# A change to a kernel

A Trainium2 kernel in raw Bass. Each change is traced through the code before it is run; then its result is given, and at the end why.

## The inputs

From the reference program:

~~~python
D_MODEL = 1024
BATCH = 1
SEQ = 1024
DEPTH = 1
N_META = 16
CHUNK = 128
Q_BLOCK = 128
PAD = CHUNK - N_META
D_SSD = 2 * D_MODEL
SSD_HEAD_DIM = 64
H_SSD = D_SSD // SSD_HEAD_DIM
SSD_GROUPS = 4
D_STATE = 128
CONV_K = 4
CONV_DIM = D_SSD + 2 * SSD_GROUPS * D_STATE
H_ATT = 16
ATT_HEAD_DIM = 64
D_ATT = H_ATT * ATT_HEAD_DIM
N_COLS = D_SSD + CONV_DIM + H_SSD + D_ATT + 3 * D_ATT + H_ATT + 2 * D_MODEL
EPS = 1e-6
PLE_DIM = 256
HEAD_DIM = 64
DIFF_HEADS = 4
DIFF_QK = 2 * HEAD_DIM
DIFF_V = 2 * HEAD_DIM
DIFF_WIDTH = DIFF_HEADS * DIFF_V
DIL_HEADS = 8
DIL_WIDTH = DIL_HEADS * HEAD_DIM
DIL_PATTERNS = ((128, 1), (512, 4), (2048, 16))
MIX_WIDTH = DIFF_WIDTH + DIL_WIDTH
NORM_EPS = 1e-6
MASK_VALUE = -1e30
IN_SPLIT_SIZES = (
    DIFF_HEADS * DIFF_QK,
    DIFF_HEADS * DIFF_QK,
    DIFF_WIDTH,
    DIL_WIDTH,
    DIL_WIDTH,
    DIL_WIDTH,
    MIX_WIDTH,
)
IN_WIDTH = sum(IN_SPLIT_SIZES)
_drawn_inputs = setup_inputs
def setup_inputs(seed=0):
    out = dict(first_inputs(seed))
    for name, value in second_inputs(seed + 1).items():
        if name != "x":
            out[name + "_2"] = value
    return out
def setup_inputs(seed=0):
    import zlib
    import numpy as np
    out = dict(_drawn_inputs(seed))
    spreads = {}
    factors = {'mix_norm_g_2': 6.635,
     'diff_q_norm_g_2': 8.0,
     'diff_k_norm_g_2': 8.0,
     'lambda_q1_2': 6.07,
     'lambda_k1_2': 4.399,
     'lambda_k2_2': 3.909,
     'diff_sub_norm_g_2': 8.0,
     'dil_q_norm_g_2': 8.0,
     'dil_k_norm_g_2': 8.0,
     'ple_norm_g_2': 8.0}
    for name, (base, spread) in spreads.items():
        noise = np.random.default_rng([zlib.crc32(name.encode()), seed]).standard_normal(out[name].shape)
        drawn = base * np.exp(spread * noise) if base else spread * noise
        out[name] = __import__('jax').numpy.asarray(drawn.astype(out[name].dtype))
    for name, factor in factors.items():
        out[name] = (out[name] * factor).astype(out[name].dtype)
    return out
~~~

## The kernel

This version passes the check below. Parts that the changes do not touch are left out, as marked.

~~~python
import concourse.bass as bass
from concourse import mybir
from contextlib import ExitStack
import math
F32 = mybir.dt.float32
F32R = mybir.dt.float32r
BF16 = mybir.dt.bfloat16
ALU = mybir.AluOpType
ACT = mybir.ActivationFunctionType
P = 128
D = 1024
T = 1024
META = 16
L = META + T
KT = D // P
# ... lines 16 to 66 left out
class Weights:
    def __init__(self, nc, ctx, src):
        self.nc, self.src, self.base = nc, src, -2
        self.raw = ctx.enter_context(nc.sbuf_tensor("w_raw", [P, 2, KT, P], F32))
        self.hi = ctx.enter_context(nc.sbuf_tensor("w_hi", [P, 2, KT, P], F32R))
        self.lo = ctx.enter_context(nc.sbuf_tensor("w_lo", [P, 2, KT, P], F32R))
# ... lines 73 to 77 left out
        self.ready = s("split")
# ... lines 79 to 82 left out
    def load(self, eng, i, per, n, row=None):
        m = i * per + (self.base + n + 2)
        eng.wait_ge(self.raw_free, m + 1)
        src = self.src[bass.ds(m if row is None else row, 1)].rearrange("a p k -> (a p) k")
        eng.dma_start(self.raw[:, n % 2].rearrange("p k n -> p (k n)"), src).then_inc(self.loaded[n % 2], 16)
    def split(self, eng, i, per, n):
        m = i * per + (self.base + n + 2)
        r = n % 2
        eng.wait_ge(self.loaded[r], i * (8 * per) + 8 * (self.base + n - r + 2) + 16)
        eng.wait_ge(self.used, m + 1)
        eng.sem_inc(self.turns, 1)
        self.nc.gpsimd.tensor_scalar(self.hi[:, r], self.raw[:, r], 1.0, 1.0, ALU.mult, ALU.mult).then_inc(self.hi_done, 1)
        eng.wait_ge(self.hi_done, m + 1)
        self.nc.gpsimd.tensor_tensor(self.lo[:, r], self.raw[:, r], self.hi[:, r].bitcast(F32),
                                     ALU.subtract).then_inc(self.ready, 1)
        eng.wait_ge(self.ready, m + 1)
        eng.sem_inc(self.raw_free, 1)
# ... lines 100 to 104 left out
def lead_phase(nc, K, xT, gain, u_hi, u_lo):
    NCH = CH + 1
    with ExitStack() as ctx:
        sb = lambda n, sh, dt=F32: ctx.enter_context(nc.sbuf_tensor("x_" + n, sh, dt))
        xt = sb("tok", [P, NCH, D])
        squares, un = sb("squares", [P, D]), sb("un", [P, 2, KT, P])
# ... lines 111 to 114 left out
        turned, copied, squared, rooted, inverted, diag_ok, spread, scaled, hi_ok, lo_ok = (s(n) for n in
# ... lines 116 to 140 left out
        def _(pe):
# ... lines 142 to 146 left out
            def first_projection(j, chunks):
                K.W.wait(pe, 0, 0, 2)
                pe.wait_ge(lo_ok, chunks)
# ... lines 150 to 169 left out
        def _(act):
            def high(c):
                act.wait_ge(scaled, c + 1)
                nc.scalar.activation(u_hi[:, :, cols_of(c)], un[:, c % 2, :, 0:size(c)], ACT.Copy).then_inc(hi_ok, 1)
            act.wait_ge(set_ok, 1)
            for c in range(NCH):
# ... lines 176 to 180 left out
                nc.scalar.activation(total[0:n, c:c + 1], total[0:n, c:c + 1], ACT.Sqrt, scale=1.0 / D, bias=K.eps[0:n, 0:1]).then_inc(rooted, 1)
# ... lines 182 to 187 left out
        def _(dve):
            def low(c):
                dve.wait_ge(hi_ok, c + 1)
                nc.vector.tensor_tensor(u_lo[:, :, cols_of(c)], un[:, c % 2, :, 0:size(c)], u_hi[:, :, cols_of(c)].bitcast(F32),
                                        ALU.subtract).then_inc(lo_ok, 1)
# ... lines 193 to 195 left out
            for c in range(NCH):
# ... lines 197 to 206 left out
                least(dve, lo_ok, c - 1)
# ... lines 208 to 213 left out
        def _(pool):
# ... lines 215 to 219 left out
            pool.wait_ge(hi_ok, 3)
            K.W.split(pool, 0, 0, 0)
def ssd_phase(nc, K, u_hi, u_lo, sm):
    NCH, NP = CH + 1, 6 * 3
    with ExitStack() as ctx:
        sb = lambda n, sh, dt=F32: ctx.enter_context(nc.sbuf_tensor(n, sh, dt))
        W = K.W
# ... lines 227 to 304 left out
        def _(pool):
# ... lines 306 to 309 left out
            W.split(pool, 0, 0, -1)
            for g in range(GROUPS):
                for n in range(6):
                    W.split(pool, g, 10, n)
                if g == 0:
                    pool.wait_ge(sm_ok, 1)
                for c in range(8):
# ... lines 317 to 322 left out
                    if c % 2 == 1:
                        W.split(pool, g, 10, 6 + c // 2)
            for i in range(EARLY - 2):
                W.split(pool, GROUPS - 1, 10, 10 + i)
        @block.tensor
        def _(pe):
# ... lines 329 to 373 left out
            def one(g, more):
# ... lines 375 to 424 left out
                def outputs(c):
# ... lines 426 to 430 left out
                    for f in range(4):
                        at = lambda j: ps[64 * j:64 * j + 64, 512 * y_bank(c) + P * f:512 * y_bank(c) + P * (f + 1)]
                        for j in range(2):
                            r = 2 * f + j
                            nc.tensor.matmul(at(j), state[:, (c - 1) % 2, 64 * r:64 * (r + 1)], cd[:, c % 3, r], start=True, stop=False)
                        for j in range(2):
                            r = 2 * f + j
                            last = nc.tensor.matmul(at(j), xdt[:, c % 2, 64 * r:64 * (r + 1)], seg[:, c % 3, r], start=False, stop=True)
# ... lines 439 to 460 left out
                for i in range(2):
# ... lines 462 to 464 left out
                    elif i == 1:
# ... lines 466 to 477 left out
        def _(act):
# ... lines 479 to 492 left out
            def one(g, more):
# ... lines 494 to 501 left out
                def exps(d):
# ... lines 503 to 506 left out
                    elif more:
# ... lines 508 to 516 left out
                for t in range(1, 6):
# ... lines 518 to 520 left out
                    elif t == 1:
# ... lines 522 to 525 left out
                    elif t == 3:
# ... lines 527 to 531 left out
                    elif t == 4:
# ... lines 533 to 599 left out
        def _(dve):
# ... lines 601 to 658 left out
            for g in range(GROUPS):
# ... lines 660 to 737 left out
                for c in range(NCH):
# ... lines 739 to 746 left out
                    elif c + 2 <= 8:
# ... lines 748 to 770 left out
def ssd_out_phase(nc, K, u_hi, u_lo, res, late):
    NY = 16
    with ExitStack() as ctx:
        sb = lambda n, sh, dt=F32: ctx.enter_context(nc.sbuf_tensor(n, sh, dt))
        W = K.W
# ... lines 776 to 779 left out
        hi_ok, lo_ok, done, copied, stored = s("hi"), s("lo"), s("done"), s("copied"), K.pssd_st
# ... lines 781 to 793 left out
        def _(pool):
            for n in (-2, -1):
                W.split(pool, 0, NY, n)
            for h in range(2):
                for n in range(NY - h):
                    W.split(pool, h, NY, n)
        @block.tensor
        def _(pe):
# ... lines 802 to 804 left out
            for h in range(2):
                for f in range(8):
                    pe.wait_ge(copied, h * 8 + f + 1)
                    for p in range(2):
                        W.wait(pe, h, NY, 2 * f + p)
                        for k in range(KT):
                            if f == 0:
                                pe.wait_ge(lo_ok, h * NY + 8 * p + k + 1)
# ... lines 813 to 816 left out
        def _(act):
            act.sem_inc(copied, 4)
            def fetch(h, q):
                if h == 1:
                    act.wait_ge(lo_ok, 4 * q + 4)
                act.dma_start(yraw[:, 4 * q:4 * q + 4], y_src[h, q]).then_inc(y_in[q], 16)
            def split(h, k):
                act.wait_ge(y_in[k // 4], 16 * h + 16)
                nc.scalar.activation(y_hi[:, k], yraw[:, k], ACT.Copy).then_inc(hi_ok, 1)
# ... lines 826 to 848 left out
            for k in range(8):
                split(0, k)
            late_gate(1)
            for k in range(8, NY):
                split(0, k)
# ... lines 854 to 859 left out
            for k in range(8):
                split(1, k)
            finish(0, 7)
            for k in range(8, NY):
                split(1, k)
# ... lines 865 to 868 left out
        def _(dve):
            for k in range(2 * NY):
                dve.wait_ge(hi_ok, k + 1)
                nc.vector.tensor_tensor(y_lo[:, k % NY], yraw[:, k % NY], y_hi[:, k % NY].bitcast(F32), ALU.subtract).then_inc(lo_ok, 1)
# ... lines 873 to 880 left out
def fox_phase(nc, K, u_hi, u_lo, fm):
# ... lines 882 to 904 left out
    parts = lambda us: [(u, k) for u in us for k in range(KT)]
    head, rest = parts(lows), parts([Z0, Z1, V0, V1, V2])
# ... lines 907 to 914 left out
    with ExitStack() as ctx:
        sb = lambda n, sh, dt=F32: ctx.enter_context(nc.sbuf_tensor(n, sh, dt))
        W = K.W
# ... lines 918 to 940 left out
        ST, MX, OB, FB = 0, 1024, 2048, 3072
# ... lines 942 to 979 left out
        def _(pool):
            W.split(pool, 0, 4, -1)
            for h in range(PAIRS):
                for n in range(4):
                    W.split(pool, h, 4, n)
# ... lines 985 to 991 left out
        def _(pe):
# ... lines 993 to 1048 left out
            def maxima(g, r, x):
# ... lines 1050 to 1057 left out
                for i, a, e, o in pieces[x]:
                    d0, d1 = max(a, META + P * i), min(e, META + P * (i + 1))
                    at = lambda j, c: MX + 512 * j + o + c - a
                    for j in range(2):
                        last = nc.tensor.matmul(ps[:, at(j, a):at(j, e)], q_hi[64 * j:64 * j + 64, r, P * i:P * i + P],
                                                k_hi[64 * j:64 * j + 64, r, a:e], start=True, stop=(d0 >= d1))
                    if d0 < d1:
                        for m in range(2):
                            for j in range(2):
                                last = nc.tensor.matmul(ps[:, at(j, d0):at(j, d1)], K.halfid[64 * j:64 * j + 64, m, :],
# ... lines 1068 to 1095 left out
            def one(p, r, more, after):
                for x in range(NU):
                    if x + 1 < NU:
                        scores(p, r, x + 1)
                    elif more:
# ... lines 1101 to 1145 left out
        def _(act):
# ... lines 1147 to 1190 left out
            def step(p, r, x, more):
# ... lines 1192 to 1195 left out
                elif more:
# ... lines 1197 to 1336 left out
def merge_phase(nc, K, u_hi, u_lo, fm, h_hi, h_lo):
    with ExitStack() as ctx:
        sb = lambda n, sh, dt=F32: ctx.enter_context(nc.sbuf_tensor(n, sh, dt))
        W = K.W
# ... lines 1341 to 1346 left out
        y_in, hi_ok, lo_ok, p_in = [s(f"yin{k}") for k in range(4)], s("hi"), s("lo"), [s("pin0"), s("pin1")]
# ... lines 1348 to 1376 left out
        def _(pool):
            for n in range(3 * KT - EARLY + 1):
                W.split(pool, 0, 0, n)
        @block.tensor
        def _(pe):
            for f in range(KT):
                for n in range(3) if f < FULL else [2]:
# ... lines 1384 to 1387 left out
                    else:
# ... lines 1389 to 1391 left out
                        if f == 0:
                            pe.wait_ge(lo_ok, KT)
# ... lines 1394 to 1412 left out
        def _(act):
# ... lines 1414 to 1422 left out
            for k in range(KT):
# ... lines 1424 to 1426 left out
                nc.scalar.activation(y_hi[:, k], raw[:, k % 4], ACT.Copy).then_inc(hi_ok, 1)
                if 1 <= k <= 4:
                    act.wait_ge(lo_ok, k)
# ... lines 1430 to 1432 left out
            for f in range(KT):
# ... lines 1434 to 1447 left out
                if f == KT - 2:
                    act.wait_ge(lo_ok, KT)
# ... lines 1450 to 1468 left out
        def _(dve):
# ... lines 1470 to 1474 left out
            for k in range(KT):
                if k == 4:
                    dve.wait_ge(lo_ok, 4)
                    dve.wait_ge(last_ok, 2)
                    nc.vector.tensor_tensor(raw[:, 3, 512:T], num, zT, ALU.mult).then_inc(last_ok, 1)
                dve.wait_ge(hi_ok, k + 1)
                nc.vector.tensor_tensor(y_lo[:, k], raw[:, k % 4], y_hi[:, k].bitcast(F32), ALU.subtract).then_inc(lo_ok, 1)
# ... lines 1482 to 1506 left out
def post_phase(nc, K, a_hi, a_lo, o1, x1, row_of):
# ... lines 1508 to 1513 left out
    with ExitStack() as ctx:
        sb = lambda n, sh, dt=F32: ctx.enter_context(nc.sbuf_tensor("o_" + n, sh, dt))
        W = K.W
# ... lines 1517 to 1524 left out
        hi_ok, lo_ok, unit, copied, squared, summed = (s(n) for n in ["hi", "lo", "unit", "copied", "squared", "summed"])
# ... lines 1526 to 1554 left out
        def _(pool):
            for n in range(1, UNITS):
                W.split(pool, 0, 0, n)
        @block.tensor
        def _(pe):
# ... lines 1560 to 1569 left out
            for u in range(2, UNITS):
# ... lines 1571 to 1573 left out
                for k in range(KT):
                    if u == KT:
                        pe.wait_ge(lo_ok, k + 1)
# ... lines 1577 to 1596 left out
        def _(act):
            def high(k):
                act.wait_ge(m_in[k], 16)
                nc.scalar.activation(a_hi[:, k, SECOND], raw[:, k], ACT.Copy).then_inc(hi_ok, 1)
            def root(n, src):
                nc.scalar.activation(rs[:, :], src, ACT.Sqrt, scale=1.0 / D, bias=K.eps[:, 0:1]).then_inc(rooted, 1)
# ... lines 1603 to 1633 left out
        def _(dve):
            tt = nc.vector.tensor_tensor
            def low(k):
                dve.wait_ge(hi_ok, k + 1)
                tt(a_lo[:, k, SECOND], raw[:, k], a_hi[:, k, SECOND].bitcast(F32), ALU.subtract).then_inc(lo_ok, 1)
# ... lines 1639 to 1642 left out
            def split(k):
                dve.wait_ge(h_hi, k + 1)
                tt(a_lo[:, k, FIRST], un[:, k % 2], a_hi[:, k, FIRST].bitcast(F32), ALU.subtract).then_inc(h_lo, 1)
# ... lines 1646 to 1654 left out
                gather(u)
            ch = Chain(dve, lam_c)
            dve.wait_ge(lam_in, 32)
            vv = lam[:, :, :].rearrange("p (a b) n -> p a b n", b=2)
            ch.link(tt(pr[:, :, :], vv[:, :, 0], vv[:, :, 1], ALU.mult))
            ch.link(nc.vector.reduce_sum(ex[:, :], pr[:, :, :], axis=mybir.AxisListType.X))
            dve.wait_ge(lam_e, 1)
            ch.link(tt(K.neglam[:, :], ex[:, 1:2], ex[:, 0:1], ALU.subtract))
            ch.link(nc.vector.tensor_scalar(K.neglam[:, :], K.neglam[:, :], -LAM0, None, ALU.add))
            ch.link(nc.vector.tensor_scalar(K.outgain[:, :], par[:, 2:3], 1.0 - LAM0, None, ALU.mult))
            gather(7)
            invert(0)
            dve.wait_ge(x0_in, 16 * KT)
            dve.wait_ge(copied, KT)
            for k in range(KT):
                tt(o0[:, k], o0[:, k], rs[:, :], ALU.mult).then_inc(scaled, 1)
                dve.wait_ge(scaled, k + 1)
                tt(x0[:, k], x0[:, k], o0[:, k], ALU.add).then_inc(added, 1)
            invert(1)
            for ks in highs_in.values():
                for k in ks:
                    least(dve, h_lo, k - 1)
                    nc.vector.scalar_tensor_tensor(un[:, k % 2], x0[:, k], gain_h[:, k:k + 1], rs[:, :], ALU.mult, ALU.mult).then_inc(un_ok, 1)
                    if k >= 1:
                        split(k - 1)
            split(KT - 1)
def mixers_phase(nc, K, u_hi, u_lo, strips, pt, S, V_p, acc0, o1, x1, row_of):
    PASSES, DIFF, U, SPAN = 8, 4, 16, 2 * T - P
    diff = lambda p: p < DIFF
    base = lambda p: U * min(p, DIFF) + U // 2 * max(p - DIFF, 0)
    UNITS = base(PASSES)
    pass_of = lambda X: (X // U, X % U) if X < base(DIFF) else (DIFF + (X - base(DIFF)) // 8, X % 8)
    AQ = T // 4
    first_of = lambda kb: min(max(32 * kb - 16, 0), AQ - 64)
    band_at = lambda kb: first_of(kb) - 32 * kb + 32
    LISTS = [("band", 0, 1), ("band", 2, 3), ("perm", 0, 1), ("perm", 2, 3), ("band", 4, 5), ("band", 6, 7), ("perm", 4, 5), ("perm", 6, 7)]
    GK0, GK1, GQ0, GQ1, GV0, GV1, GZ0, GZ1 = range(8)
    HK, HQ, HV, HZ = range(4)
    order = lambda q: [GK0, GQ0, GV0, GZ0, GK1, GQ1, GZ1, GV1] if q == 0 else list(range(8))
    place = lambda q, g: order(q).index(g)
# ... lines 1695 to 1703 stand in the diff
        return [(order(q)[i // KT], i % KT) for i in range(n, n + parts(q)[x])]
    pass_pieces = {7: [0], 8: [1], 9: [2], 10: [3], 11: [4, 5], 12: [6, 7], 13: [8], 14: [9], 15: [10]}
    early = lambda p, x: {13: [(GK0, k) for k in range(6)], 14: [(GK0, k) for k in range(6, KT)]}.get(x, []) if p < 0 else []
    def smalls(p, x):
        q, out = p + 1, []
        if x == 2 and p >= 0:
            out.append(("T", p, 1))
        if x == 6 and p >= 0 and diff(p):
            out.append(("E", p, 1))
        if x == 1 and p >= 1 and diff(p - 1):
            out.append(("N", p - 1, 1))
        if x == 9 and p >= 0 and diff(p):
            out.append(("N", p, 0))
        if x == 0 and p >= 1 and not diff(p - 1):
            out.append(("D", p - 1, 1))
        if x == (11 if p == PASSES - 1 else 13) and p >= 0 and not diff(p):
            out.append(("D", p, 0))
        if x in (0, 2) and p >= 0 and not diff(p):
            out.append(("P", p, x // 2))
        if q < PASSES:
            if x in sums_of(q):
                out.append(("S", q, sums_of(q)[x]))
            if x == (3 if q == 0 else 12 if diff(p) else 13):
                out.insert(0, ("T", q, 0))
            if x == 14:
                out.append(("E", q, 0) if diff(q) else ("EB", q, 0))
            if x == 15 and not diff(q):
                out.append(("EP", q, 0))
        return out
    number = {}
    for p in range(-1, PASSES):
        for x in range(U):
            for it in smalls(p, x):
                number[it] = len(number)
    number[("D", PASSES - 1, 1)] = len(number)
    roots = {it: n for n, it in enumerate(it for it in number if it[0] in "SN")}
    is_late = lambda p, x, it: it[0] == "E" and x == 6 or it[0] in ("D", "P", "EB", "EP") or it[0] == "T" and (p < 0 or x == 13) or it[0] == "S" and p >= 0 and scored(p, x) is None
    def scored(p, x):
        if p >= DIFF:
            return base(p) + x // 2 if x % 2 == 0 else None
        X = U * p + x + 1
        return X if 0 <= X < base(DIFF) else None
    def valued(p, x):
        if 0 <= p < DIFF:
            return U * p + x
        if p >= DIFF and (x == U - 1 or x % 2 == 0 and x > 0):
            return base(p) + (7 if x == U - 1 else x // 2 - 1)
        return None
    def pieces(p, x):
        if x < 5 and p >= 0 and diff(p):
            return [(p, 11 + x)]
        if p < 0:
# ... lines 1756 to 1762 stand in the diff
        W = K.W
        k_hi, k_lo = sb("khi", [P, 2, T], F32R), sb("klo", [P, 2, T], F32R)
        q_hi, q_lo = sb("qhi", [P, 2, T], F32R), sb("qlo", [P, 2, T], F32R)
        V, tok = sb("v", [P, CH, 2, 64]), sb("tokens", [P, 2, T], F32R)
        vT, zT = sb("vT", [P, 2, 512]), sb("zT", [P, 4, 512])
        sq, un = sb("sq", [P, 2, 512]), sb("un", [P, 2, 512])
        mn, eq, ek = sb("maxrows", [P, 160]), sb("queryrows", [P, 2, 512], F32R), sb("keyrows", [P, P], F32R)
        num, den = sb("num", [P, 512]), sb("den", [P, 512])
        par = sb("par", [P, 2, 3])
        mx, nm, ls, ln = (sb(n, [P, 2, 8, 2]) for n in ("max", "negmax", "sum", "logsum"))
        inv = mx
        lse, lseh = sb("lse", [P, 8]), sb("lse_hi", [P, 8], F32R)
        s = lambda n: semaphore(nc, ctx, "a_" + n)
        const_ok, cleared, par_in, strip_in = s("const"), s("cleared"), s("par_in"), [s("strip_in0"), s("strip_in1")]
        gfull, gfree, sfull, sfree = s("proj_full"), s("proj_free"), s("small_full"), s("small_free")
        sq_ok, rs_ok, rs_c, un_ok, hi_ok, lo_ok = s("squared"), s("rs"), s("rs_chain"), s("scaled"), s("hi"), s("lo")
        mx_full, ttr_ok, neg_ok, qexp_ok, ln_ok, lse_c, mn_ok = (s(n) for n in
            ["keys_full", "max", "negmax", "sums", "logsum", "lse_chain", "maxrows"])
        st_ok, add_ok, exp_ok, w_ok, pv_ok = (s(n) for n in ["scores", "added", "exp", "w", "values"])
        acc_ok, o_ok, den_ok, den_c, inv_ok, num_ok, y_ok, z_ok = (s(n) for n in ["sums_gathered", "o_copied", "den", "den_chain", "inverted", "num", "y", "z"])
        root_c, step_ok = s("root_chain"), s("newton")
        stored = [s(f"stored{i}") for i in range(4)]
        tok_ok = s("tokens")
        rootx, invx, scalex, addx_ok, sqx_ok, sumx = (s(n) for n in ["rootx", "invx", "scalex", "addx", "sqx", "sumx"])
        unx_ok, hix_ok, lox_ok, kept = (s(n) for n in ["unx", "hix", "lox", "kept"])
        block = ctx.enter_context(nc.Block())
        ps = K.psum
        ST, MX, OB, GB = 0, 1024, 2048, 3072
        gbank = lambda n: ps[:, GB + 512 * (n % 2):GB + 512 * (n % 2) + 512]
        junk = acc0[:, :, :].rearrange("p j c -> p (j c)")
        turned = lambda t: t.rearrange("p (a c) -> p c a", c=4)
        classes = lambda t: t.rearrange("p (c a) -> p c a", c=4)
        rows_of = lambda t, kb, n=64: classes(t)[:, :, first_of(kb):first_of(kb) + n]
        lows = lambda l: mn[:, 0:P].rearrange("p (j b l) -> p b j l", j=2, l=2)[:, :, :, l]
        def place_of(p, x, it):
            if it[0] in ("EB", "EP"):
                return MX
            if p < DIFF:
                return OB + 512 * (x < 8)
            return MX if x < 9 or p == PASSES - 1 else OB
        placed = {it: place_of(p, x, it) for p in range(-1, PASSES) for x in range(U) for it in smalls(p, x)}
        placed[("D", PASSES - 1, 1)] = MX
        small = lambda it: ps[:, placed[it]:placed[it] + 512]
        ms = lambda it: vT[:, (number_of(it[1], it[2]) if it[0] == "S" else 1 - it[2]) % 2]
# ... lines 1807 to 1823 left out
        y2 = lambda it: sq[:, 1] if it[0] == "N" else vT[:, 0] if it[2] == GQ1 else den[:, :]
# ... lines 1825 to 1828 left out
        biased = lambda q, i: pt[:, 0:2].rearrange("p j f c -> p j (f c)") if q == 0 and i in (1, 3) else S[:, :]
# ... lines 1830 to 1850 left out
        def _(sp):
# ... lines 1852 to 1877 left out
            for p in range(PASSES):
                q = p + 1
                if p == LAST:
                    sp.wait_ge(lo_ok, 4 * PASSES)
# ... lines 1882 to 1911 left out
            for h in range(2):
                store(PASSES - 1, h)
            for i in range(4):
                sp.wait_ge(stored[i], 16 * len(range(i, 2 * PASSES, 4)))
        @block.gpsimd
        def _(pool):
            def split_rows(q, g):
                c = number_of(q, g)
                if g in (GK0, GK1):
                    hi, lo = k_hi[:, q % 2], k_lo[:, q % 2]
                else:
                    hi, lo = q_hi[:, q % 2], q_lo[:, q % 2]
                at, new = slice(512 * (g % 2), 512 * (g % 2) + 512), un[:, c % 2]
                hi, lo = (t[:, at] if diff(q) else classes(t)[:, :, P * (g % 2):P * (g % 2) + P] for t in (hi, lo))
                if not diff(q):
                    new = turned(new)
                least(pool, st_ok, base(q - 1) if q else 0)
                pool.wait_ge(un_ok, c + 1)
                nc.gpsimd.tensor_copy(hi, new).then_inc(hi_ok, 1)
                if g in (GQ0, GQ1) and q >= DIFF:
                    if q > DIFF:
                        pool.wait_ge(st_ok, base(q - 1) + 4)
                    nc.gpsimd.tensor_copy(tok[:, 0, at], un[:, c % 2]).then_inc(tok_ok, 1)
                pool.wait_ge(hi_ok, c + 1)
                nc.gpsimd.tensor_tensor(lo, new, hi.bitcast(F32), ALU.subtract).then_inc(lo_ok, 1)
            def key_tokens(q, i):
                pool.wait_ge(lo_ok, 4 * q + 4)
                pool.wait_ge(mx_full, base(q) + 6)
                source = (k_hi, k_lo)[i][:, q % 2].bitcast(F32)
                nc.gpsimd.tensor_copy(turned(tok[:, i]), classes(source)).then_inc(tok_ok, 1)
            opening = {1: 0, 2: 1, 3: 2, 4: 3, 5: 4, 7: 5, 9: 6}
            for p in range(-1, PASSES):
                q = p + 1
                for x in range(U):
                    if q < PASSES and x in normed_at(q):
                        split_rows(q, normed_at(q)[x])
                    if q < PASSES and not diff(q) and x in (13, 14):
                        key_tokens(q, x - 13)
                    if p < 0:
                        if x in opening:
# ... lines 1952 to 1959 stand in the diff
                raw, b = pws[i].rearrange("p (b c) -> p b c", b=2), slice(2 * i, 2 * i + 2)
                nc.gpsimd.tensor_copy(pw_hi[:, b], raw).then_inc(w_hi_ok, 1)
                pool.wait_ge(w_hi_ok, i + 1)
                nc.gpsimd.tensor_tensor(pw_lo[:, b], raw, pw_hi[:, b].bitcast(F32), ALU.subtract).then_inc(w_lo_ok, 1)
            for n in (35, 36):
                W.split(pool, 0, 0, n)
        @block.tensor
        def _(pe):
            def project(q, g, k):
                n = 8 * q + place(q, g)
                a = 512 * (g % 2)
                if k == 0:
                    least(pe, gfree, n - 1)
                    if q == 0 or g % 2 == 0:
                        W.wait(pe, 0, 0, tile_of(q, g))
                if n == KT // 2:
                    pe.wait_ge(lox_ok, k + 1)
                w = tile_of(q, g) % 2
                last = gemm_k(nc, gbank(n), W.hi[:, w], W.lo[:, w], u_hi[:, k, a:a + 512], u_lo[:, k, a:a + 512], k)
                if k == KT - 1:
                    last.then_inc(gfull, 1)
            def extra(it):
                kind, q, g = it
                least(pe, sfree, number[it])
                bank = small(it)
                if kind == "D":
                    if placed[it] != MX:
                        pe.wait_ge(o_ok, 2 * q + g + 1)
                    pe.wait_ge(acc_ok, 16 * (q - DIFF) + 12 + 4 * g)
                    for j in range(2):
                        last = nc.tensor.matmul(bank[64 * j:64 * j + 64], K.ones[:, 0:64], S[:, j, 512 * g:512 * g + 512], start=True, stop=True)
                if kind == "S":
                    pe.wait_ge(sq_ok, number_of(q, g) + 1)
                    last = nc.tensor.matmul(bank, K.pairs[:, :], sq[:, number_of(q, g) % 2], start=True, stop=True)
                if kind == "N":
                    pe.wait_ge(o_ok, 2 * q + g + 1)
                    last = nc.tensor.matmul(bank, K.ones[:, :], den[:, :], start=True, stop=True)
                if kind == "T":
                    pe.wait_ge(gfree, 8 * q + place(q, GV0 + g) + 1)
                    if q > DIFF and g == 0:
                        pe.wait_ge(o_ok, 2 * q - 1)
                    for m in range(4):
                        last = nc.tensor.transpose(bank[:, P * m:P * m + P], vT[:, g, P * m:P * m + P], K.ident[:, :])
                if kind == "P":
                    for c in range(4):
                        last = nc.tensor.transpose(bank[:, P * c:P * c + P], turned(vT[:, g])[:, c], K.ident[:, :])
                if kind == "E":
                    pe.wait_ge(mn_ok, 4 * q + 2 * g + 2)
                    for m in range(4):
                        b = 4 * g + m
                        last = nc.tensor.transpose(bank[:, P * m:P * m + P], mn[:, 2 * b:2 * b + P], K.ident[:, :])
                if kind == "EB":
                    pe.wait_ge(ttr_ok, base(q) + 8)
                if kind in ("EB", "EP"):
                    for b in range(8):
                        n = 2 * b + (16 if kind == "EP" else 0)
                        to = ps[:, MX + P * b:MX + P * b + P]
                        last = nc.tensor.transpose(to, mn[:, n:n + P], K.ident[:, :])
# ... lines 2018 to 2024 stand in the diff
                if not diff(q):
                    if a == 0 and q > DIFF:
                        pe.wait_ge(sfree, number[("S", q, GQ1)] + 1)
                    if a in (0, 4):
                        pe.wait_ge(tok_ok, 4 * (q - DIFF) + 1 + a // 4)
                    for s, b in enumerate(LISTS[a][1:]):
                        for j in range(2):
                            r, at = slice(64 * j, 64 * j + 64), MX + 512 * j + AQ * s
                            mine, seen = list_tile(q_hi[r, q % 2], tok[r, 0], a, b), list_reach(k_hi[r, q % 2], a, b)
                            last = nc.tensor.matmul(ps[:, at:at + AQ], mine, seen, start=True, stop=True)
                    last.then_inc(mx_full, 1)
                    return
                qs, ks = slice(P * i, P * i + P), slice(512 * f, 512 * f + 512)
                for t, (qa, ka) in enumerate([(q_hi, k_hi), (q_hi, k_lo), (q_lo, k_hi)]):
                    for j in range(2):
                        r = slice(64 * j, 64 * j + 64)
                        last = nc.tensor.matmul(ps[:, key_bank(q, a) + 512 * j:key_bank(q, a) + 512 * j + 512], qa[r, q % 2, qs], ka[r, q % 2, ks],
                                                start=(t == 0), stop=(t == 2))
                last.then_inc(mx_full, 1)
            def scores(X):
                p, u = pass_of(X)
                if X == 0:
                    pe.wait_ge(const_ok, 1)
                    pe.wait_ge(ttr_ok, 10)
                if u == 0:
                    pe.wait_ge(lo_ok, 4 * p + 4)
                if u % 8 == 0:
                    pe.wait_ge(sfree, number[("E", p, u // 8) if diff(p) else ("EP", p, 0)] + 1)
                least(pe, add_ok, X)
                if not diff(p):
                    if u == 0:
                        pe.wait_ge(tok_ok, 4 * (p - DIFF) + 4)
                    for s, (kind, b) in enumerate(blocks(u)):
                        out = lambda j: ps[:, ST + 512 * j + AQ * s:ST + 512 * j + AQ * s + AQ]
                        rows = lambda j: slice(64 * j, 64 * j + 64)
                        for t, (ka, qa, i) in enumerate([(k_hi, q_hi, 0), (k_hi, q_lo, 0), (k_lo, q_hi, 1)]):
                            for j in range(2):
                                nc.tensor.matmul(out(j), chosen(ka[rows(j), p % 2], tok[rows(j), i], kind, b), reached(qa[rows(j), p % 2], kind, b),
                                                 start=(t == 0), stop=False)
                        for j in range(2):
# ... lines 2065 to 2079 left out
            def values(X):
# ... lines 2081 to 2087 left out
                if kb == 0 and h == 1:
                    pe.wait_ge(sfree, number[("S", p + 1, GQ1)] + 1)
# ... lines 2090 to 2094 left out
            def spread(X, p, u):
                if u == 0:
                    pe.wait_ge(sfree, number[("EP", p, 0)] + 1)
# ... lines 2098 to 2105 left out
                for s, (kind, b) in enumerate(blocks(u)):
                    for h in range(2) if kind == "band" else [b // 4]:
                        for j in range(2):
                            out = ps[64 * j:64 * j + 64, OB + 512 * h:OB + 512 * h + 512].rearrange("p (c a) -> p c a", c=2)
                            w = pt[:, X % 3, j, AQ * s:AQ * s + AQ]
                            if kind == "band":
                                last = nc.tensor.matmul(out[:, :, first_of(b):first_of(b) + 64], V[:, b, j], classes(w)[:, 2 * h:2 * h + 2],
                                                        start=(b == 0), stop=False, skip_group_check=True)
                            else:
                                last = nc.tensor.matmul(out[:, b // 2 % 2], V_p[:, b // 2, b % 2, j], w,
                                                        start=False, stop=(b % 4 == 3), skip_group_check=True)
                last.then_inc(pv_ok, 1)
            def turn_p(k):
                pe.wait_ge(p_got, 32)
                if k == 0:
                    pe.wait_ge(gfree, 8 * PASSES)
                for c in range(CH):
                    at = turn_bank(k, c // 4) + P * (c % 4)
                    last = nc.tensor.transpose(ps[:, at:at + P], p_in(c)[:, P * k:P * (k + 1)], K.ident[:, :])
                last.then_inc(pturn, 1)
            def embed(n):
                f, h = n // 2, n % 2
                if n == 0:
                    pe.wait_ge(w_lo_ok, 2)
                    pe.wait_ge(p_lo_ok, 4)
                least(pe, ple_ok, n - 1)
                gemm(nc, gbank(n), of(pw_hi, f), of(pw_lo, f), lambda k: p_hi(k, h), lambda k: p_lo(k, h), kk=2).then_inc(ple_mm, 1)
            pe.sem_inc(gfull, 1)
            for p in range(-1, PASSES):
                q = p + 1
                for x in range(U):
                    X = scored(p, x)
                    gemms = share(q, x) if q < PASSES else []
                    late = [it for it in smalls(p, x) if is_late(p, x, it)]
                    behind = [it for it in smalls(p, x) if it not in late and X is not None and it[0] == "S"]
                    for it in smalls(p, x):
                        if it not in late + behind:
                            extra(it)
                    if X is not None:
                        scores(X)
# ... lines 2146 to 2152 stand in the diff
                        if n == 2:
                            for it in late:
                                extra(it)
                        if (q, g) != (0, GK0):
                            project(q, g, k)
                        for j in totals_x.get((x, n + 1), []) if p < 0 else []:
                            pe.wait_ge(sqx_ok, j + 1)
                            nc.tensor.matmul(ps[:, 512:1024], K.ones[:, :], sqx(j), start=(j == 0), stop=(j == KT - 1)).then_inc(sumx, 1)
                    if len(gemms) < 3:
                        for it in late:
                            extra(it)
                    for g, k in early(p, x):
                        project(1, g, k)
                    for qa in todo:
                        keys(*qa)
                    if p == LAST and x == 0:
                        turn_p(0)
                        turn_p(1)
                    if p == LAST and x in PLE_AT:
                        for n in PLE_AT[x]:
                            embed(n)
                    if valued(p, x) is not None:
                        values(valued(p, x))
            for n in (13, 14):
                embed(n)
            extra(("D", PASSES - 1, 1))
            embed(15)
            pe.wait_ge(add_ok, UNITS)
            for u, ks in ((0, range(LAST)), (1, range(2)), (0, [LAST]), (1, range(2, KT))):
                W.wait(pe, 0, 0, 36 + u)
                for k in ks:
                    if u == 0:
                        pe.wait_ge(mix_lo, k + 1)
                    last = gemm_k(nc, ps[:, 512 * u:512 * u + 512], W.hi[:, u], W.lo[:, u], u_hi[:, k, 0:512], u_lo[:, k, 0:512], k)
                if u == 0 and LAST in ks:
                    last.then_inc(gfull, 1)
        @block.scalar
        def _(act):
            def empty(q, g):
# ... lines 2192 to 2195 left out
                if g <= GQ1:
# ... lines 2197 to 2199 left out
                    least(act, lo_ok, c - 1)
                    nc.scalar.activation(un[:, c % 2], gbank(n), ACT.Copy).then_inc(gfree, 1)
                elif g <= GV1:
# ... lines 2203 to 2213 left out
            def serve(it):
                kind, q, g = it
                if kind == "EP":
                    return
                act.wait_ge(sfull, number[it] + 1)
                if kind == "S":
                    if number_of(q, g) >= 4 * q + 2:
                        act.wait_ge(un_ok, number_of(q, g) - 1)
                    if g == GK0 and q >= 2 and diff(q - 2):
# ... lines 2223 to 2228 left out
                if kind == "D":
# ... lines 2230 to 2240 left out
                if kind == "EB":
                    nc.scalar.activation(classes(junk), turned(ps[:, MX:MX + T]), ACT.Copy, scale=-8.0).then_inc(sfree, 1)
                if kind == "E":
# ... lines 2244 to 2247 left out
            def inverse_root(it):
                kind, q, g = it
                y, done, n = (sq[:, number_of(q, g) % 2], rs_ok, roots[it]) if kind == "S" else (den[:, :], den_ok, roots[it])
# ... lines 2251 to 2256 left out
                if kind == "S" and g == GQ1:
                    act.wait_ge(un_ok, 4 * q + 3)
                if kind == "S" and g == GK0 and q == 0:
                    act.wait_ge(lox_ok, KT)
                if kind == "S" and g == GK0 and q >= 2:
# ... lines 2262 to 2291 left out
            def root_x(n, bank):
                nc.scalar.activation(num[:, :], bank, ACT.Sqrt, scale=1.0 / D, bias=K.eps[:, 0:1]).then_inc(rootx, 1)
# ... lines 2294 to 2333 left out
            for p in range(-1, PASSES):
                q = p + 1
                for x in range(U):
                    X = scored(p, x)
# ... lines 2338 to 2345 left out
                    late = [it for it in smalls(p, x) if is_late(p, x, it)]
# ... lines 2347 to 2349 left out
                    if p == LAST and x == 0:
                        serve(("D", LAST - 1, 1))
# ... lines 2352 to 2357 left out
                    if X is not None:
# ... lines 2359 to 2361 left out
                    for it in late:
                        if it != ("D", LAST - 1, 1):
# ... lines 2364 to 2384 left out
            serve(("D", PASSES - 1, 1))
# ... lines 2386 to 2392 left out
        def _(dve):
# ... lines 2394 to 2401 left out
            def add(X):
# ... lines 2403 to 2412 left out
                for s, (kind, b) in enumerate(blocks(u)):
                    at = slice(AQ * s, AQ * s + AQ)
                    last = tt(shaped(pt[:, X % 3, :, at], kind), shaped(bank[:, :, at], kind), bias_of(p, kind, b), ALU.add)
                last.then_inc(add_ok, 1)
            def scale(q, g):
                c = number_of(q, g)
                dve.wait_ge(rs_ok, c + 1)
                t = 1 if g <= GK1 else 0
                gain = par[:, 0 if diff(q) else 1, t:t + 1]
                it = ("S", q, g)
# ... lines 2423 to 2452 left out
            def reach(q, a):
                if a == 0:
                    dve.wait_ge(strip_in[q % 2], 16 * (q // 2) + 16)
                    dve.wait_ge(sfull, number[("E", q - 1, 1) if diff(q - 1) else ("EP", q - 1, 0)] + 1)
                    if q == DIFF:
                        nc.vector.memset(mn[:, 1:160:2], 0.0)
                dve.wait_ge(mx_full, base(q) + a + 1)
                for s, n in enumerate(LISTS[a][1:]):
                    kind, b = list_block(a, n)
                    row = 2 * n if kind == "band" else 16 + 2 * b
                    for j in range(2):
                        at = 512 * j + AQ * s
                        last = nc.vector.tensor_tensor_reduce(out=shape1(junk[:, at:at + AQ], kind), in0=shape1(ps[:, MX + at:MX + at + AQ], kind),
# ... lines 2466 to 2468 left out
            def merge_rows(q):
                dve.wait_ge(sfull, number[("EP", q, 0)] + 1)
                dve.wait_ge(sfree, number[("EB", q, 0)] + 1)
# ... lines 2472 to 2476 left out
            def lse_rows(q, h):
# ... lines 2478 to 2489 left out
                if n:
                    dve.wait_ge(sfull, number[("E", q - 1 + h, 1 - h)] + 1)
# ... lines 2492 to 2494 left out
            def accumulate(X):
                p, u = pass_of(X)
                dve.wait_ge(exp_ok, X + 1)
                if u == 0 and p == DIFF:
                    dve.wait_ge(qexp_ok, 16 * DIFF)
                if u == 0 and p > DIFF:
                    dve.wait_ge(sfull, number[("D", p - 1, 1)] + 1)
                every = S[:, :, :].rearrange("p j (c a) -> p j c a", c=4)
                for s, (kind, b) in enumerate(blocks(u)):
                    w = pt[:, X % 3, :, AQ * s:AQ * s + AQ]
                    if u or s:
                        dve.wait_ge(acc_ok, 16 * (p - DIFF) + 2 * u + s)
# ... lines 2507 to 2512 left out
                    else:
                        own = S[:, :, AQ * (b // 2):AQ * (b // 2) + AQ]
                        last = tt(own, own, w, ALU.add)
                    last.then_inc(acc_ok, 1)
            def invert(p, h, part):
                dve.wait_ge(sfree, number[("D", p, h)] + 1)
# ... lines 2519 to 2526 left out
            def finish(p, h):
# ... lines 2528 to 2532 left out
                else:
                    dve.wait_ge(inv_ok, 2 * (n - 2 * DIFF) + 2)
# ... lines 2535 to 2575 left out
            for p in range(-1, PASSES):
                q = p + 1
                for x in range(U):
                    X = scored(p, x)
                    if X is not None:
# ... lines 2581 to 2600 left out
                    if q < PASSES and x in normed_at(q):
                        scale(q, normed_at(q)[x])
                    for n, a in pieces(p, x):
                        maxima(n, a)
                    if X is not None and X < base(DIFF):
                        weigh(X)
                    elif X is not None:
# ... lines 2608 to 2616 left out
def tail_phase(nc, K, xr, a_hi, a_lo):
# ... lines 2618 to 2620 left out
    with ExitStack() as ctx:
        sb = lambda n, sh, dt=F32: ctx.enter_context(nc.sbuf_tensor("t_" + n, sh, dt))
        W = K.W
# ... lines 2624 to 2631 left out
        hi_ok, lo_ok, unit, added, squared, summed = (s(n) for n in ["hi", "lo", "unit", "added", "squared", "summed"])
# ... lines 2633 to 2670 left out
        def _(pool):
            for n in range(1, 2 * UNITS - 2):
                W.split(pool, 0, 0, n)
        @block.tensor
        def _(pe):
# ... lines 2676 to 2686 left out
            for u in range(2, UNITS):
# ... lines 2688 to 2690 left out
                for k in range(KT):
                    if u == KT:
                        pe.wait_ge(lo_ok, k + 1)
# ... lines 2694 to 2715 left out
        def _(act):
            def high(k):
                act.wait_ge(mix_in[k], 16)
                nc.scalar.activation(a_hi[:, k, 512:T], raw[:, k], ACT.Copy).then_inc(hi_ok, 1)
            def root(h):
                act.wait_ge(summed, h + 1)
                least(act, scaled, KT * h)
                nc.scalar.activation(rs[:, :], bank(SUM + h), ACT.Sqrt, scale=1.0 / D, bias=K.eps[:, 0:1]).then_inc(rooted, 1)
# ... lines 2724 to 2746 left out
            act.wait_ge(lo_ok, KT)
# ... lines 2748 to 2760 left out
        def _(dve):
            tt = nc.vector.tensor_tensor
            def low(k):
                dve.wait_ge(hi_ok, k + 1)
                tt(a_lo[:, k, 512:T], raw[:, k], a_hi[:, k, 512:T].bitcast(F32), ALU.subtract).then_inc(lo_ok, 1)
# ... lines 2766 to 2783 left out
            for u in range(UNITS):
# ... lines 2785 to 2792 left out
                at = xr[:, u % KT, half_of(u)]
                tt(at, at, unit_bank(u), ALU.add).then_inc(added, 1)
# ... lines 2795 to 2799 left out
            for v in range(UNITS):
# ... lines 2801 to 2807 left out
                at = xr[:, v % KT, half_of(v)]
                tt(at, at, gate[:, v % 2], ALU.add).then_inc(sum_ok, 1)
def program(nc, d, s):
    K = Kernel(d, s)
    with ExitStack() as top:
# ... lines 2813 to 2819 left out
        K.W = Weights(nc, top, K.d["w_all"])
# ... lines 2821 to 2824 left out
        K.pssd_st = [top.enter_context(nc.semaphore(f"pssd_stored{r}")) for r in range(2)]
# ... lines 2826 to 2848 left out
        with ExitStack() as two:
            sb2 = lambda n, sh, dt=F32: two.enter_context(nc.sbuf_tensor(n, sh, dt))
            SPAN = 2 * T - P
# ... lines 2852 to 2856 left out
            with ExitStack() as c2:
                sb3 = lambda n, sh, dt=F32: c2.enter_context(nc.sbuf_tensor(n, sh, dt))
                strips, pt, S = sb3("a_strips", [P, 2, SPAN]), sb3("a_exp", [P, 3, 2, 512]), sb3("a_biased", [P, 2, T])
                V_p, acc0 = sb3("a_classes", [P, 4, 2, 2, 64]), sb3("a_sums", [P, 2, 512])
                held = V_p[:, :, :, :, :].rearrange("p c h t d -> p (c h t d)")
                o1 = lambda k: pt[:, k // 2, k % 2] if k < 6 else S[:, 0, 512 * (k - 6):512 * (k - 5)]
                x1 = lambda k: (strips[:, 1, 512 * k:512 * k + 512] if k < 3 else held[:, 512 * (k - 3):512 * (k - 2)] if k < 5
                                else acc0[:, 0] if k == 5 else S[:, 1, 512 * (k - 6):512 * (k - 5)])
# ... lines 2865 to 2867 left out
                mixers_phase(nc, K, h_hi, h_lo, strips, pt, S, V_p, acc0, o1, x1, mix_row)
# ... lines 2869 to 2878 left out
def kernel(**inputs):
# ... lines 2880 to 2948 left out
    ins["out"] = nc.dram_tensor("out_0", (1, T, D), F32, kind="ExternalOutput").ap()
# ... lines 2950 to 2962 left out
~~~

## The check

Each version is built for the chip and then run in the instruction-level simulator with its race detector on. The run must end, and the outputs must be finite and agree with the reference within bounds. A version can fail by a data race, a semaphore race, a deadlock, NaN or inf, wrong values, a read of memory that it has not written, or a refusal by the build. The simulator fills memory that was never written with NaN and refuses most reads of bytes that still belong to an earlier tile.

## Change 1, to the kernel above

~~~diff
--- before.py
+++ after.py
@@ -1695,9 +1695,9 @@
     number_of = lambda q, g: 4 * q + [n for n in order(q) if n <= GQ1].index(g)
     tile_of = lambda q, g: place(q, g) if q == 0 else 4 * q + 4 + g // 2
     ends_tile = lambda q, g: q == 0 or g % 2 == 1
-    sums_of = lambda q: {4: GK0, 5: GQ0, 6: GK1, 8: GQ1} if q == 0 else {3: GK0, 4: GK1, 5: GQ0, 7: GQ1}
-    normed_at = lambda q: {5: GK0, 6: GQ0, 7: GK1, 9: GQ1} if q == 0 else {4: GK0, 5: GK1, 6: GQ0, 8: GQ1}
-    parts = lambda q: [8, 8, 8, 8, 8, 3, 5, 2, 2, 2, 2, 2, 2, 2, 2, 0] if q == 0 else [3, 3, 3, 3, 4, 4, 4, 4, 4, 3, 3, 3, 3, 4, 4, 4] if q == 1 else [5, 5, 5, 5, 4, 4, 4, 4, 4, 3, 3, 3, 3, 4, 4, 4]
+    sums_of = lambda q: {4: GK0, 5: GQ0, 6: GK1, 8: GQ1} if q == 0 else {3: GK0, 4: GK1, 5: GQ0, 7: GQ1} if q <= DIFF else {2: GK0, 3: GK1, 4: GQ0, 6: GQ1}
+    normed_at = lambda q: {5: GK0, 6: GQ0, 7: GK1, 9: GQ1} if q == 0 else {4: GK0, 5: GK1, 6: GQ0, 8: GQ1} if q <= DIFF else {3: GK0, 4: GK1, 5: GQ0, 7: GQ1}
+    parts = lambda q: [8, 8, 8, 8, 8, 3, 5, 2, 2, 2, 2, 2, 2, 2, 2, 0] if q == 0 else [3, 3, 3, 3, 4, 4, 4, 4, 4, 3, 3, 3, 3, 4, 4, 4] if q == 1 else [5, 5, 5, 5, 4, 4, 4, 4, 4, 3, 3, 3, 3, 4, 4, 4] if q <= DIFF else [6, 6, 6, 6, 6, 4, 3, 3, 3, 3, 3, 3, 3, 3, 3, 3]
     totals_x = {(1, 4): [0], (1, 8): [1, 2], (2, 4): [3, 4], (2, 8): [5, 6, 7]}
     def share(q, x):
         n = sum(parts(q)[:x]) + (KT if q == 1 else 0)
@@ -1756,7 +1756,7 @@
             return [(0, a) for a in {8: [0], 9: [1], 10: [2, 3], 11: [4, 5], 12: [6, 7], 13: [8], 14: [9], 15: [10]}.get(x, [])]
         if p + 1 >= PASSES:
             return []
-        at = pass_pieces if diff(p + 1) else {8: [0], 9: [1], 10: [2, 3], 11: [4, 5], 12: [6], 13: [7]}
+        at = pass_pieces if diff(p + 1) else {8: [0], 9: [1], 10: [2, 3], 11: [4, 5], 12: [6], 13: [7]} if p + 1 == DIFF else {6 + a: [a] for a in range(8)}
         return [(p + 1, a) for a in at.get(x, [])]
     with ExitStack() as ctx:
         sb = lambda n, sh, dt=F32: ctx.enter_context(nc.sbuf_tensor("a_" + n, sh, dt))
@@ -1952,8 +1952,8 @@
                             W.split(pool, 0, 0, opening[x])
                     elif x == 0 and p < LAST:
                         W.split(pool, 0, 0, 4 * p + 7)
-                    elif x in (4, 8, 12) and q < PASSES:
-                        W.split(pool, 0, 0, 4 * q + 3 + x // 4)
+                    elif q < PASSES and x in ((4, 8, 12) if q <= DIFF else (3, 8, 12)):
+                        W.split(pool, 0, 0, 4 * q + 3 + (x + 1) // 4)
             pool.wait_ge(w_got, 32)
             pool.wait_ge(gfull, 8 * PASSES)
             for i in range(2):
@@ -2018,7 +2018,10 @@
                 last.then_inc(sfull, 1)
             def keys(q, a):
                 i, f = a // 2, a % 2
-                pe.wait_ge(lo_ok, 4 * q + (3 if a < (8 if diff(q) else 4) else 4))
+                if diff(q):
+                    pe.wait_ge(lo_ok, 4 * q + (3 if a < 8 else 4))
+                else:
+                    pe.wait_ge(hi_ok, 4 * q + (3 if a < 4 else 4))
                 least(pe, ttr_ok, base(q) + a if q or a >= 11 else a - 1)
                 if q == 0 and a == 1:
                     pe.wait_ge(rootx, 2)
@@ -2146,7 +2149,7 @@
                     for it in behind:
                         extra(it)
                     todo = pieces(p, x)
-                    if todo and x != 7:
+                    if todo and x not in (6, 7):
                         keys(*todo[0])
                         todo = todo[1:]
                     for n, (g, k) in enumerate(gemms):
~~~

### Trace

1. The diff by hunk.
 - `sums_of` and `normed_at`: for q > DIFF (5, 6, 7) each norm step moves one x earlier. This touches `sfull`/`sfree` numbering, vT, sq and un slots, and `split_rows` on the pool.
 - `parts`: a new row for q > 4 spreads the 64 projection pieces (gbank, `gfull`, `gfree`).
 - `pieces`: for q > 4 key lists sit at x = 6..13, one each (PSUM MX, `mx_full`, `ttr_ok`).
 - Pool `W.split` goes from x = 4 to x = 3 for q > 4 (W slots, `turns`, `ready`).
 - `keys`: a non-diff q waits on `hi_ok` instead of `lo_ok`.
 - `todo and x not in (6, 7)`: keys at x = 6 are issued after the gemms.

2. Sum of the new `parts`: 6·5 = 30, then 4 gives 34, then ten 3s give 64. The old row gives 20+20+12+12 = 64. Both end at 64 pieces, so `share` covers all eight groups.
 For q > 4 the prefix sums are 6, 12, 18, 24, 30, 34, 37, 40, 43, 46, 49, 52, 55, 58, 61, 64. `order(q)` is 0..7, so GK0 is pieces 0-7, GK1 8-15, GQ0 16-23, GQ1 24-31.
 GK0 ends in x=1, GK1 in x=2, GQ0 in x=3, GQ1 in x=5 (pieces 30-33). The sums are at x = 2, 3, 4, 6, so each follows the end of its group by at least one x. In the old row GK0 ended at x=1, GK1 at x=3, GQ0 at x=4, GQ1 at x=6, with sums at 3, 4, 5, 7. The spacing is the same.

3. Weight tiles. `tile_of(q, g)` = 4q+4+g//2; PE waits for a tile only at even g. Tile for GK is 4q+4, GQ 4q+5, GV 4q+6, GZ 4q+7.
 Pool: at x=0 with p = q-1, `4*p+7` = 4q+3; at x = 3, 8, 12: 4q+3+(4//4) = 4q+4, 4q+3+9//4 = 4q+5, 4q+3+13//4 = 4q+6. The old x = 4, 8, 12 give 4q+4, 4q+5, 4q+6. The index sequence is identical in both. For q ≤ 4, x = 4, 8, 12 under (x+1)//4 gives 5//4 = 1, 9//4 = 2, 13//4 = 3: unchanged.
 The pool split numbering `n` in `split` uses `base + n + 2`, so tile t is split n = t-2 or thereabouts; the x=0 split of 4q+3 corresponds to tile 4q+5 if the split leads by two. The last splits before the tail are (35, 36), and final `W.wait(pe, 0, 0, 36 + u)` wants 36 and 37. p < LAST (6 or 7) gives at most 4·6+7 = 31 at x=0; for q=7 the x splits are 32, 33, 34; then 35, 36. PE's q=7 tiles are 32..35. So tile n is made by split n or an offset the left-out `wait` applies.

4. Deadlock test over the splits. If split n makes tile n, then q=5 GK (tile 24) at x=0 would need split 24, which pool issues at x=3 of the same p, behind `split_rows(GK0)` at x=3, which needs the GK0 projection: a certain cycle, and the passing code would share it (split at x=4, tile at x=0). So the offset is not zero. Since `used` is waited for at `m + 1` with slot n%2 and ready counts, the head start matters: post_phase splits begin at n=1 while PE units begin at 2, and `W.split(pool, 0, 0, 35), (36)` against waits for 36, 37 implies that split n makes tile n+1.
 Then x=0 split 4q+3 makes tile 4q+4 (GK), x=3 split 4q+4 makes tile 4q+5 (GQ), x=8 makes 4q+6 (GV), x=12 makes 4q+7 (GZ).

5. Against the new gemm rate: GQ0 begins at piece 16, which lies in x=2 (pieces 12-17). PE at x=2 waits for tile 4q+5, made by pool at x=3. Does pool reach x=3's split without PE passing x=2? Pool's x=3 first runs `split_rows(q, GK0)`: it needs `un_ok` from DVE's `scale` at x=3, which needs `rs_ok` from the GK0 sum.
 The S item at x=2: in PE's loop it is either `behind`, late or plain. p = q-1 ≥ 4, so scored(p, 2) = base+1 is not None; GK0's S is `behind`, issued after `scores` and before the gemms of x=2. So PE issues it before blocking at piece 16. Pool at x=3 can finish `split_rows(GK0)` and then split tile 4q+5, provided ACT and DVE reach it.

6. Do ACT and DVE reach x=3 while PE sits in x=2's gemms? `late` at x=2 for p ≥ 4: `("P", p, 1)` and `("T", p, 1)`, of which P is late. With n == 2 in the gemms, the late item is issued after two pieces; pieces 12, 13 precede it, pieces 14, 15 follow, then 16 blocks. So P is issued before the block.
 After the gemms come `values(valued(p, 2))` = base+0. PE issues this only after the block. DVE at x=3 comes after its x=2 work; scored(p, 3) is None for p ≥ 4, so `add` at x=3 does not occur. DVE's x=2 covers X = base+1: `add` needs `st_ok` from scores, issued. `accumulate(X)` needs `exp_ok`, from ACT.
 ACT's exp of X = base+1 writes pt slot X%3, which is free of values(base+1) until base+4. Printed lines show nothing there requiring values(base).

7. The old schedule: piece 16 lay in x=3 (pieces 15-19), with sum GK0 also at x=3 `scored(p,3)` None hence late, issued before gemm n=2 (piece 17), and the split at pool x=4 after `split_rows(GK0)` at x=4. There the wait at piece 16 is n=1 of x=3 and `late` is issued at n == 2, that is, after project of piece 16. That would place the late S after the blocking wait, and pool's split after `split_rows(GK0)` would need that S: a cycle in passing code. So step 4's offset is wrong.

8. Correction: split n must make tile n+2 (consistent with `self.base + n + 2`, and `base = -2` initially where split(0,0,0) first appears as m=0 in lead). In the final part, 35 and 36 are then split numbers relative to `base`, which a left-out line sets. Tile 37 last with split 36 supports n+1, though, unless `wait` counts differently. With n+1, the old x=0 gives 4q+4, and x=4 gives 4q+5 needed at x=3 piece 16 (old prefix 5, 10, 15). Is q ≤ 4 similar? Old row: q=2 diff has sum GK0 at x=3, scored not None, so `behind` and issued first; pool x=4 `split_rows(GK0)` follows. For diff the sum comes before the wait at piece 16. For q=5 with p=4, scored(4,3) is None, `is_late` true, issued at n==2, i.e. before piece 17 and after piece 16. 9. The split offset settled by lead_phase: `K.W.split(pool, 0, 0, 0)` feeds `K.W.wait(pe, 0, 0, 2)`, and `early` projects tile 8 at p=-1, x=13 after split 6. So split n makes tile n+2. Step 5's tile numbers are withdrawn: x=0 makes GQ, x=3 GV (needed at piece 32, x=5), x=8 GZ (piece 48, x=10), x=12 the next GK. The slot for the x=3 split is freed by GK's last piece, 15, in x=2. Weights close.

10. `keys` on `hi_ok`: the printed non-diff branch reads only `q_hi`, `tok[r, 0]` and `k_hi`; no lo tensor. `hi_ok` reaches 4q+3 after the GQ0 copy, and `tok_ok` is still waited for at a = 0 and 4. Beyond what `hi_ok` and `tok_ok` cover, the removed wait ordered only the lo writes, which are not read here.

11. Small-bank order at the new x=2 for p=4, q=5. `smalls(4, 2)` appends `("T", 4, 1)`, then `("P", 4, 1)` (x in (0, 2), p not diff), then `("S", 5, GK0)`. So `number` is t, t+1, t+2.
 PE: P is late by `it[0] in ("D", "P", "EB", "EP")`. S is not late, because `scored(4, 2)` = base+1; it enters `behind`. T is issued first, then `scores`, then `extra(S)`, and P only at `if n == 2` in the gemms.
 Can `extra(S)` pass? Its first line is `least(pe, sfree, number[it])`, requiring t+2 frees of items 0..t+1. That includes P's free, and P has not been issued. The other waits, such as `sfree, number[...] + 1` for one item's release, show that the count has no head start. ACT's `serve` likewise waits `sfull, number[it] + 1`.
 PE is in order at this wait, and no other engine can free a P that was never transposed. In the old table S stood at x = 3, 4, 5, 7, where no P falls, so the numbering matched the issue order.

12. Remaining: keys(q,0) at x=6 follows S GQ1 through its `sfree` wait, and `tok` waits for `st_ok` base+4 from the scores of x=6, which precede the keys. These close.

13. Forecast: the inversion in step 11 is certain on every schedule, first at p=4, x=2. PE waits for a small bank that only its own later instruction can bring to release, so the run hangs. The body of `least` is left out, but every printed use is a wait for a count. No earlier fault was found.

Verdict before the run: it deadlocks (chance of passing: 4 in 100).

### Result

The version deadlocked.

~~~text
DeadlockException: Deadlock detected!
simulate(): machine quiescent with 7 timeline(s) still parked — deadlock:
  Core 0: ACT waits for PE, PE waits for ACT.
  Core 0: ACT is stuck at I-24415 (EventSemaphore, just before kernel.py:2250): a_small_full (Sem180) is 49 and must be >= 51. PE I-21663 (Matmult, kernel.py:1993) would add 1, but comes 1 instruction after I-21662, where PE is stuck; 38 more instructions would add to it.
  Core 0: PE is stuck at I-21662 (EventSemaphore, just before kernel.py:1993): a_small_free (Sem179) is 49 and must be >= 50. ACT I-24416 (Activation, kernel.py:2250) would add 1, but comes 1 instruction after I-24415, where ACT is stuck; 38 more instructions would add to it.
  Core 0: PL is stuck at I-18842 (TensorCopy, kernel.py:1930): a_scaled (Sem175) is 20 and must be >= 21. DVE I-25981 (TensorScalarPtr, kernel.py:2430) would add 1, but comes 11 instructions after I-25965, where DVE is stuck; 11 more instructions would add to it.
  Core 0: SP is stuck at I-18470 (DMACopy, kernel.py:1864): a_y (Sem154) is 7 and must be >= 8. DVE I-25975 (TensorTensor, kernel.py:2550) would add 1, but comes 7 instructions after I-25965, where DVE is stuck; 8 more instructions would add to it.
  Core 0: DVE is stuck at I-25965 (EventSemaphore, just before kernel.py:2514): a_exp (Sem163) is 65 and must be >= 66. ACT I-24418 (Activation, kernel.py:2269) would add 1, but comes 2 instructions after I-24415, where ACT is stuck; 30 more instructions would add to it.
~~~

## Trying a fix

Step 11 found it: PE's `a_small_free` is 49 and must be 50, so S, number 50, awaits unissued P, number 49. ACT's `a_small_full` wait for 51 is S too. Marking S late at `x == 2` restores numbered order on both engines, with S behind the exponential.

~~~diff
--- before.py
+++ after.py
@@ -1738,5 +1738,5 @@
     number[("D", PASSES - 1, 1)] = len(number)
     roots = {it: n for n, it in enumerate(it for it in number if it[0] in "SN")}
-    is_late = lambda p, x, it: it[0] == "E" and x == 6 or it[0] in ("D", "P", "EB", "EP") or it[0] == "T" and (p < 0 or x == 13) or it[0] == "S" and p >= 0 and scored(p, x) is None
+    is_late = lambda p, x, it: it[0] == "E" and x == 6 or it[0] in ("D", "P", "EB", "EP") or it[0] == "T" and (p < 0 or x == 13) or it[0] == "S" and p >= 0 and (x == 2 or scored(p, x) is None)
     def scored(p, x):
         if p >= DIFF:
~~~

T, P and S are now issued and served by number. S comes at `n == 2`, before piece 16; two late items already shared x = 13, ahead of piece 55, so that pattern has run. Later sums meet no P. The risk is a second fault in the earlier norms: `den`, `vT` and `sq` are reused sooner, and their guards are largely left out. That uncertainty keeps the chance moderate. Chance of passing: 66 in 100.

The patched version passed the check.

The run confirms that `x == 2` in `is_late` ends the hang and that the earlier norm steps, piece table and key waits pass together; none was tested alone, and the patched version was not run on a chip. The patch cures the fault. It gives up issuing this sum before pieces 12 and 13, and ahead of ACT's exponential. Numbering P after the sum in `smalls` is another place, untried.

## Why change 1 failed

The rule is that a bank item guarded by a count of releases equal to its number, with no head start, cannot pass until every lower-numbered item has been released, so on one in-order engine the numbering must follow the issue order. It comes from the code's counting waits and is confirmed by the message. Before the change no S shared an x with a P. A chip would hang as well (not run): the Trainium skill, "Debugging Trainium Hangs", lists an unsatisfiable set of semaphore waits as a cause.

The trace in hindsight. The trace's forecast was right, and step 11 decided it. The result settles its doubt over a head start in `sfree`: item 50 waits for 50. The patched version's pass bears out steps 9, 10 and 12 as far as the check goes.

Step 2, "The spacing is the same", is false: GK0's gap from last piece to sum falls from 2 to 1; the other three stay 1. Step 5, "PE issues it before blocking at piece 16", is false: PE parks at S's `sfree` wait. Step 6, "So P is issued before the block", is false: PE never reaches P. Step 4's "implies that split n makes tile n+1", step 5's "made by pool at x=3" and step 8's "supports n+1" are false: split n makes tile n+2, as step 9 corrects. Step 4's tiles for the splits at x = 0, 3, 8 and 12, and step 6's "then 16 blocks", rest on the same wrong offset and are false too: the tile for piece 16 comes from the split at x = 0. Step 7's argument holds: under n+1 the passing code would have a cycle, so that offset is wrong. Steps 4 to 8 guessed at the left-out `Weights.wait`; step 11 rested on the left-out `least`.

To carry over. When a schedule change moves a numbered item into a step shared with other items, compare the numbering order with the issue order through every reordering class, such as `behind` and `late`. A count-based free wait ahead of a lower-numbered item on the same in-order engine hangs if the count includes that item's release.
